# A change to a kernel

A Trainium2 kernel in Tile for eight cores. Each change is traced through the code before it is run; then its result is given, and at the end why.

## The inputs

From the reference program:

~~~python
D_MODEL = 1024
BATCH = 1
SEQ = 512
DEPTH = 2
HEAD_DIM = 64
MIX_WIDTH = D_MODEL
FOURIER_WIDTH = MIX_WIDTH // 2
N_HEADS = (MIX_WIDTH - FOURIER_WIDTH) // HEAD_DIM
N_KV_HEADS = 2
KV_GROUP = N_HEADS // N_KV_HEADS
WINDOW = 128
BLOCK = 128
ROPE_THETA = 10000.0
D_FF = 2816
CONV_WIDTH = 3
EPS = 1e-6
Q_COLS = N_HEADS * HEAD_DIM
KV_COLS = N_KV_HEADS * HEAD_DIM
IN_COLS = FOURIER_WIDTH + Q_COLS + 2 * KV_COLS
kernel_name = "hybrid_fourier_swa_convffn_encoder"
_drawn_inputs = setup_float32
def setup_float32(seed: int = 0) -> dict:
    key = jax.random.key(0)
    ks = jax.random.split(key, 16)
    f32 = jnp.float32
    res_scale = (2.0 * DEPTH) ** -0.5
    def nrm(k, shape, scale):
        return jax.random.normal(k, shape, f32) * scale
    return {
        "x": nrm(ks[0], (BATCH, SEQ, D_MODEL), 1.0),
        "norm1": 1.0 + nrm(ks[1], (DEPTH, D_MODEL), 0.02),
        "w_in": nrm(ks[2], (DEPTH, D_MODEL, IN_COLS), D_MODEL ** -0.5),
        "w_fourier": nrm(ks[3], (DEPTH, FOURIER_WIDTH, FOURIER_WIDTH), FOURIER_WIDTH ** -0.5),
        "b_fourier": nrm(ks[4], (DEPTH, FOURIER_WIDTH), 0.02),
        "q_norm": 1.0 + nrm(ks[5], (DEPTH, HEAD_DIM), 0.02),
        "k_norm": 1.0 + nrm(ks[6], (DEPTH, HEAD_DIM), 0.02),
        "sink": nrm(ks[7], (DEPTH, N_HEADS), 0.5),
        "g_fourier_out": 1.0 + nrm(ks[8], (DEPTH, FOURIER_WIDTH), 0.02),
        "g_attn_out": 1.0 + nrm(ks[9], (DEPTH, Q_COLS), 0.02),
        "w_o": nrm(ks[10], (DEPTH, MIX_WIDTH, D_MODEL), MIX_WIDTH ** -0.5 * res_scale),
        "norm2": 1.0 + nrm(ks[11], (DEPTH, D_MODEL), 0.02),
        "w_up": nrm(ks[12], (DEPTH, D_MODEL, 2 * D_FF), D_MODEL ** -0.5),
        "conv_w": nrm(ks[13], (DEPTH, CONV_WIDTH, 2 * D_FF), CONV_WIDTH ** -0.5),
        "conv_b": nrm(ks[14], (DEPTH, 2 * D_FF), 0.02),
        "w_down": nrm(ks[15], (DEPTH, D_FF, D_MODEL), D_FF ** -0.5 * res_scale),
    }
def setup_float32(seed=0):
    import zlib
    import numpy as np
    out = dict(_drawn_inputs(seed))
    spreads = {}
    factors = {'norm1': 3.169,
     'b_fourier': 3.3,
     'q_norm': 6.724,
     'k_norm': 7.362,
     'sink': 8.0,
     'g_fourier_out': 6.714,
     'g_attn_out': 5.834,
     'norm2': 5.515,
     'conv_b': 5.217}
    for name, (base, spread) in spreads.items():
        noise = np.random.default_rng([zlib.crc32(name.encode()), seed]).standard_normal(out[name].shape)
        drawn = base * np.exp(spread * noise) if base else spread * noise
        out[name] = __import__('jax').numpy.asarray(drawn.astype(out[name].dtype))
    for name, factor in factors.items():
        out[name] = (out[name] * factor).astype(out[name].dtype)
    return out
def setup_inputs():
    return {k: jnp.asarray(v).astype(jnp.bfloat16) for k, v in setup_float32(0).items()}
~~~

## The kernel

This version passes the check below. Lines that stand in the diff are not repeated here, as marked.

~~~python
import numpy as np
import ml_dtypes
import concourse.bass as bass
from concourse import mybir
# ... lines 5 to 10 stand in the diff
GROUPS = [list(range(8))]
NEG = -60000.0
def input_shard_spec():
    return {"w_down": (None, ALL, None)}
def _tok(r, f):
    return 32 * r + f if f < 32 else 256 + 32 * r + (f - 32)
def _consts():
    bf = ml_dtypes.bfloat16
    n = 512
    own = np.array([[_tok(r, f) for f in range(64)] for r in range(8)])
    gtok = np.array([[[_tok(r, 4 * p + g) for g in range(4)] for p in range(16)] for r in range(8)]).reshape(128, 4)
    idx = np.arange(n)
    ang = 2.0 * np.pi * ((idx[:, None] * idx[None, :]) % n) / n
    C = np.cos(ang) / np.sqrt(n)
    S = np.sin(ang) / np.sqrt(n)
    dft = np.stack([C, -S], 0).reshape(2, 4, 128, n).transpose(2, 0, 1, 3)
    seq = np.zeros((8, 128, 4, 2, 64), np.float32)
    for r in range(8):
        seq[r, :, :, 0, :] = C[gtok][:, :, own[r]]
        seq[r, :, :, 1, :] = S[gtok][:, :, own[r]]
    d = 64
    inv = 1.0 / (10000.0 ** (np.arange(0, d, 2, dtype=np.float32) / d))
    a = own[:, None, :].astype(np.float32) * inv[None, :, None]
    cos = np.cos(a)
    sin = np.sin(a)
    cos64 = np.concatenate([cos, cos], 1)
    sin64 = np.concatenate([-sin, sin], 1)
    rope = np.stack([np.concatenate([cos64, cos64], 1), np.concatenate([sin64, sin64], 1)], 2)
    natural = own.reshape(-1)
    maskT = np.where(np.abs(own[:, :, None] - natural[None, None, :]) <= 128, 0.0, NEG)
    perm = np.zeros((128, 128))
    for i in range(128):
        j = i + 32 if (i % 64) < 32 else i - 32
        perm[j, i] = 1.0
    blk = np.zeros((128, 128))
# ... lines 46 to 65 stand in the diff
    K = {k: nc.inline_tensor(v, name="cst_" + k) for k, v in _consts().items()}
    out = outs[0]
    pid = nc.sync.partition_id()
    from contextlib import ExitStack
    with ExitStack() as st:
        cp = st.enter_context(tc.sbuf_pool(name="const", bufs=1))
        wp = st.enter_context(tc.sbuf_pool(name="wts", bufs=1))
        ap = st.enter_context(tc.sbuf_pool(name="act", bufs=1))
        tp = st.enter_context(tc.sbuf_pool(name="tmp", bufs=1))
        tq = st.enter_context(tc.sbuf_pool(name="tmp2", bufs=2))
        ps = st.enter_context(tc.psum_pool(name="ps", bufs=2))
# ... lines 77 to 125 stand in the diff
                    in_=ins["w_o"][l, 512 + 256 * hh:768 + 256 * hh, :].rearrange("(i d) c -> d i c", d=64))
        def load_ffn(l):
            wu_ = ins["w_up"][l].rearrange("(k p) f -> p k f", p=128)
            for gv in range(2):
                dma(out=W[l]["up"][:, :, gv, :], in_=wu_[:, :, bass.ds(pid * 352 + 2816 * gv, 352)])
# ... lines 131 to 225 stand in the diff
            s = next(semi)
            inc = cc.remote_dma_broadcast_einops(dst, src, remote_sem=s, **kw)
# ... lines 228 to 283 stand in the diff
                    nc.tensor.matmul(psz[:, c, :], uvg[l][:, g, 128 * c:128 * c + 128], seq[:, g, :],
                                     start=(g == 0), stop=(g == 3))
            zt = tp.tile([128, 4, 128], BF, name="zt")
            nc.scalar.copy(zt[:], psz[:])
            psf = psum([128, 4, 64], F32, "b")
            for m in range(4):
                for c in range(4):
                    for cs in range(2):
                        nc.tensor.matmul(psf[:, m, :], dft[:, cs, c, 128 * m:128 * m + 128],
                                         zt[:, c, 64 * cs:64 * cs + 64], start=(c == 0 and cs == 0),
                                         stop=(c == 3 and cs == 1))
            fb = tp.tile([128, 4, 64], BF, name="fb")
# ... lines 296 to 305 stand in the diff
                for c in range(4):
                    nc.tensor.matmul(pso[:, m, :], w["of"][:, c, 128 * m:128 * m + 128], yfn[:, c, :],
                                     start=(c == 0), stop=(c == 3))
            xf = ap.tile([128, 8, 64], F32, name="xf")
            nc.vector.tensor_tensor(xf[:], xT[:], pso[:], ALU.add)
            mx = tp.tile([128, 4], F32, name="mx")
            mb = tp.tile([128, 4], BF, name="mb")
            D = tp.tile([128, 4, 128], BF, name="D")
            for hh in range(2):
# ... lines 315 to 321 stand in the diff
            nc.vector.tensor_tensor(D[:], eye.unsqueeze(1).to_broadcast([128, 4, 128]),
# ... lines 323 to 354 stand in the diff
                for c in range(4):
                    nc.tensor.matmul(pso[:, m, :], w["oa"][:, c, 128 * m:128 * m + 128], yan[:, c, :],
                                     start=(c == 0), stop=(c == 3))
# ... lines 358 to 365 stand in the diff
            for j in range(3):
                sz = 128 if j < 2 else 96
                cv = []
                for gv in range(2):
                    pu = psum([128, 512])
# ... lines 371 to 383 stand in the diff
                nc.scalar.activation(sg[0:sz, :], cv[0][0:sz, :], ACTF.Silu)
# ... lines 385 to 390 stand in the diff
                    sz = 128 if j < 2 else 96
                    nc.tensor.matmul(pd[:], w["dn"][0:sz, j, 128 * m:128 * m + 128], acts[j][0:sz, :],
                                     start=(j == 0), stop=(j == 2))
                dst = dp[l][:].rearrange("p s m (h f) -> p m h s f", h=2)[:, m]
                src = pd[:].rearrange("p (h s f) -> p h s f", h=2, s=8)
                if m % 2:
                    nc.vector.tensor_copy(dst, src)
                else:
                    nc.scalar.copy(dst, src)
            bcast(dg[l][:], dp[l][:].rearrange("p s m f -> p s (m f)"), rearrange="R p S c -> S p R c")
            px = psum([128, 512])
            for r in range(8):
                nc.tensor.matmul(px[:], eye, dg[l][:, r, :], start=(r == 0), stop=(r == 7))
            xT = ap.tile([128, 8, 64], F32, name=f"xT{l + 1}")
            nc.vector.tensor_tensor(xT[:], x2[:], px[:].rearrange("p (a b) -> p a b", a=8), ALU.add)
        xb = ap.tile([128, 8, 64], BF, name="xb")
        nc.vector.tensor_copy(xb[:], xT[:])
        po = psum([64, 1024], BF)
        for k in range(8):
            nc.tensor.transpose(po[:, 128 * k:128 * k + 128], xb[:, k, :], eye)
        ob = ap.tile([64, 1024], BF, name="ob")
        nc.vector.tensor_copy(ob[:], po[:])
        bcast(og, ob[:], repeat="R p (a c) -> S (a p) R c", sizes={"a": 2})
        for h in range(2):
            for a in range(2):
                nc.sync.dma_start(out=out[0, 256 * h:256 * h + 256, 512 * a:512 * a + 512].rearrange("(r f) c -> f r c", f=32),
                                  in_=og[64 * a + 32 * h:64 * a + 32 * h + 32, :, :])
~~~

## The check

Each version is built for the chip and then run in the instruction-level simulator with its race detector on. The run must end, and the outputs must be finite and agree with the reference within bounds. A version can fail by a data race, a semaphore race, a deadlock, NaN or inf, wrong values, a read of memory that it has not written, or a refusal by the build. The simulator fills memory that was never written with NaN and refuses most reads of bytes that still belong to an earlier tile. Tile gives a tile its slot at its first write; tiles of one tag take their slots in the order in which the code first writes them, while other ready work may be reordered; a deadlock over slots is found when the kernel is built.

## Change 1, to the kernel above

~~~diff
--- before.py
+++ after.py
@@ -5,6 +5,7 @@
 BF = mybir.dt.bfloat16
 HF = mybir.dt.float16
 F32 = mybir.dt.float32
+I32 = mybir.dt.int32
 ACTF = mybir.ActivationFunctionType
 ALU = mybir.AluOpType
 ALL = ("core_a", "core_b", "hbm")
@@ -46,20 +47,34 @@
     blk[:64, :64] = 1.0 / 64
     blk[64:, 64:] = 1.0 / 64
     eye = np.eye(128)
-    E0 = np.zeros((128, 128))
-    E0[:, 64:] = 1.0
-    E1 = np.zeros((128, 128))
-    E1[:, :64] = 1.0
-    mats = np.stack([eye, perm, blk, np.full((128, 128), 1.0), np.full((128, 128), 1.0 / 1024),
-                     np.full((128, 128), 1.0 / 512), E0, E1], 1)
-    irep = 60000.0 * np.tile(np.eye(64), (1, 4))
+    dup = np.zeros((128, 128))
+    swp = np.zeros((128, 128))
+    epsm = np.zeros((128, 128), np.float32)
+    hi = np.float32(ml_dtypes.bfloat16(1e-6))
+    epsm[0, :] = hi
+    epsm[1, :] = 1e-6 - hi
+    for i in range(128):
+        dup[i % 64, i] = 1.0
+        swp[(i % 64 + 32) % 64, i] = 1.0
+    mats = np.stack([eye, np.full((128, 128), 1.0 / 1024), epsm, perm, blk, np.full((128, 128), 1.0),
+                     np.full((128, 128), 1.0 / 512), dup, swp], 1)
+    sel = np.zeros((128, 5, 128), np.float32)
+    bck = np.zeros((128, 5, 128), np.float32)
+    for j in range(5):
+        for hh in range(2):
+            sel[64 * hh:64 * hh + 64, j, 2 * j + hh] = 1.0 / 64
+            bck[2 * j + hh, j, 64 * hh:64 * hh + 64] = 1.0
+    irep = np.zeros((128, 2, 256), np.float32)
+    irep[64:, 0] = 60000.0 * np.tile(np.eye(64), (1, 4))
+    irep[:64, 1] = irep[64:, 0]
     return {
         "dft": dft.reshape(128, -1).astype(bf),
         "seq": seq.reshape(8 * 128, 512).astype(bf),
         "rope": rope.reshape(8 * 128, 128).astype(np.float32),
         "maskT": maskT.reshape(8 * 64, 512).astype(np.float16),
         "mats": mats.reshape(128, -1).astype(bf),
-        "irep": irep.astype(np.float16),
+        "irep": irep.reshape(128, -1).astype(np.float16),
+        "selb": np.concatenate([sel, bck], 1).reshape(128, -1).astype(np.float16),
     }
 def kernel(tc, ins, outs):
     nc = tc.nc
@@ -77,49 +92,41 @@
         def ct(shape, dt, name):
             return cp.tile(shape, dt, name=name)
         dma = nc.sync.dma_start
+        mats = ct([128, 9, 128], BF, "mats")
+        md = K["mats"][:, :].rearrange("p (a b) -> p a b", b=128)
+        nc.scalar.dma_start(out=mats[:, 0:3, :], in_=md[:, 0:3, :])
+        eye, one1k, epsm, perm, blk64, one1, one512, dupm, swpm = [mats[:, i, :] for i in range(9)]
+        prow1 = ct([16, 128], BF, "prow1")
+        nc.scalar.dma_start(out=prow1[:], in_=ins["norm1"][:, :].rearrange("l (k p) -> (l k) p", p=128))
         xr = ct([64, 1024], BF, "xr")
         x2d = ins["x"][0]
         for h in range(2):
             dma(out=xr[32 * h:32 * h + 32, :], in_=x2d[bass.ds(pid * 32 + 256 * h, 32), :])
-        mats = ct([128, 8, 128], BF, "mats")
-        dma(out=mats[:].rearrange("p a b -> p (a b)"), in_=K["mats"][:, :])
-        eye, perm, blk64, one1, one1k, one512, E0, E1 = [mats[:, i, :] for i in range(8)]
         prow = ct([128, 128], BF, "prow")
-        nc.vector.memset(prow[:], 0.0)
-        dma(out=prow[0:16, :], in_=ins["norm1"][:, :].rearrange("l (k p) -> (l k) p", p=128))
-        dma(out=prow[16:32, :], in_=ins["norm2"][:, :].rearrange("l (k p) -> (l k) p", p=128))
-        dma(out=prow[32:40, :], in_=ins["g_fourier_out"][:, :].rearrange("l (k p) -> (l k) p", p=128))
-        for l in range(2):
-            for hh in range(2):
-                dma(out=prow[40 + 4 * l:44 + 4 * l, 64 * hh:64 * hh + 64],
-                    in_=ins["g_attn_out"][l, 256 * hh:256 * hh + 256].rearrange("(i d) -> i d", d=64))
-        for l in range(2):
-            for qi, nm in enumerate(("q_norm", "k_norm")):
-                r0 = 48 + l * 4 + qi * 2
-                src = ins[nm][l:l + 1, :]
-                for hh in range(2):
-                    dma(out=prow[r0:r0 + 1, 64 * hh:64 * hh + 64], in_=src)
-                    dma(out=prow[r0 + 1:r0 + 2, 64 * hh:64 * hh + 32], in_=src[:, 32:64])
-                    dma(out=prow[r0 + 1:r0 + 2, 64 * hh + 32:64 * hh + 64], in_=src[:, 0:32])
+        nc.gpsimd.memset(prow[:], 0.0)
         W = [{}, {}]
         for l in range(2):
             W[l]["up"] = wp.tile([128, 8, 2, 352], BF, name=f"wup{l}")
             W[l]["dn"] = wp.tile([128, 3, 1024], BF, name=f"wdn{l}")
-        def load_in(l):
+        def load_kvq(l):
             W[l]["kv"] = wp.tile([128, 8, 256], BF, name="wkv")
-            W[l]["u"] = wp.tile([128, 8, 512], BF, name="wu")
             W[l]["q"] = wp.tile([128, 8, 512], BF, name="wq")
             wi = ins["w_in"][l].rearrange("(k p) c -> p k c", p=128)
             dma(out=W[l]["kv"][:], in_=wi[:, :, 1024:1280])
-            dma(out=W[l]["u"][:], in_=wi[:, :, 0:512])
             dma(out=W[l]["q"][:], in_=wi[:, :, 512:1024])
-        def load_mid(l):
+        def load_u(l):
+            W[l]["u"] = wp.tile([128, 8, 512], BF, name="wu")
+            dma(out=W[l]["u"][:], in_=ins["w_in"][l].rearrange("(k p) c -> p k c", p=128)[:, :, 0:512])
+        bfp = [ct([128, 512], BF, f"bfp{l}") for l in range(2)]
+        for l in range(2):
+            nc.gpsimd.memset(bfp[l][:], 0.0)
+        def load_f(l):
             W[l]["f"] = wp.tile([128, 4, 512], BF, name="wf")
+            dma(out=W[l]["f"][:], in_=ins["w_fourier"][l].rearrange("(k p) c -> p k c", p=128))
+            dma(out=bfp[l][0:1, :], in_=ins["b_fourier"][l:l + 1, :])
+        def load_o(l):
             W[l]["of"] = wp.tile([128, 4, 1024], BF, name="wof")
             W[l]["oa"] = wp.tile([128, 4, 1024], BF, name="woa")
-            W[l]["bf"] = wp.tile([1, 512], BF, name="bfr")
-            dma(out=W[l]["f"][:], in_=ins["w_fourier"][l].rearrange("(k p) c -> p k c", p=128))
-            dma(out=W[l]["bf"][:], in_=ins["b_fourier"][l:l + 1, :])
             dma(out=W[l]["of"][:], in_=ins["w_o"][l, 0:512, :].rearrange("(k p) c -> p k c", p=128))
             for hh in range(2):
                 dma(out=W[l]["oa"][64 * hh:64 * hh + 64],
@@ -131,95 +138,131 @@
             wd_ = ins["w_down"][l]
             dma(out=W[l]["dn"][:, 0:2, :], in_=wd_[0:256, :].rearrange("(j p) c -> p j c", p=128))
             dma(out=W[l]["dn"][0:96, 2, :], in_=wd_[256:352, :])
-        load_in(0)
+        load_kvq(0)
+        dma(out=mats[:, 3:9, :], in_=md[:, 3:9, :])
+        selb = ct([128, 10, 128], HF, "selb")
+        dma(out=selb[:].rearrange("p a b -> p (a b)"), in_=K["selb"][:, :])
+        dma(out=prow[48:50, 0:64], in_=ins["q_norm"][:, :])
+        dma(out=prow[50:52, 0:64], in_=ins["k_norm"][:, :])
         rope = ct([128, 2, 64], F32, "rope")
         dma(out=rope[:].rearrange("p a b -> p (a b)"), in_=K["rope"][bass.ds(pid * 128, 128), :])
+        load_u(0)
+        kkt = ct([128, 2, 2, 512], HF, "kkt")
+        kk = [[kkt[:, l, hh, :] for hh in range(2)] for l in range(2)]
+        qq = ct([128, 2, 4, 64], HF, "qq")
         seq = ct([128, 4, 128], BF, "seq")
         dma(out=seq[:].rearrange("p a b -> p (a b)"), in_=K["seq"][bass.ds(pid * 128, 128), :])
-        kk, qq = [], []
-        for l in range(2):
-            kk.append([ct([128, 512], HF, f"kk{l}{hh}") for hh in range(2)])
-        qq = [ct([128, 4, 64], HF, f"qq{hh}") for hh in range(2)]
+        dma(out=qq[:].rearrange("p h a b -> p (h a b)"), in_=K["irep"][:, :])
         for hh in range(2):
             o = slice(64 - 64 * hh, 128 - 64 * hh)
-            dma(out=qq[hh][o].rearrange("p a b -> p (a b)"), in_=K["irep"][:, :])
             for l in range(2):
-                dma(out=kk[l][hh][o], in_=K["maskT"][bass.ds(pid * 64, 64), :])
+                dma(out=kkt[o, l, hh, :], in_=K["maskT"][bass.ds(pid * 64, 64), :])
         dft = ct([128, 2, 4, 512], BF, "dft")
         dma(out=dft[:].rearrange("p a b c -> p (a b c)"), in_=K["dft"][:, :])
+        load_f(0)
+        dma(out=prow[32:40, :], in_=ins["g_fourier_out"][:, :].rearrange("l (k p) -> (l k) p", p=128))
         sinkb = ct([128, 16], BF, "sinkb")
+        sk = ins["sink"].tensor if hasattr(ins["sink"], "tensor") else ins["sink"]
         for i2 in range(2):
-            dma(out=sinkb[64 * i2:64 * i2 + 64, 0:8],
-                in_=ins["sink"][:, :].rearrange("l (hp i) -> i (l hp)", i=2)[i2:i2 + 1, :].to_broadcast([64, 8])
-                if False else bass.AP(tensor=ins["sink"].tensor if hasattr(ins["sink"], "tensor") else ins["sink"],
-                                      offset=i2, ap=[[0, 64], [2, 8]]))
-        load_mid(0)
-        crow = ct([128, 128], BF, "crow")
-        nc.vector.memset(crow[:], 0.0)
+            dma(out=sinkb[64 * i2:64 * i2 + 64, 0:8], in_=bass.AP(tensor=sk, offset=i2, ap=[[0, 64], [2, 8]]))
+        load_o(0)
         for l in range(2):
-            for gv in range(2):
-                for j in range(3):
-                    sz = 128 if j < 2 else 96
-                    r0 = ((l * 2 + gv) * 3 + j) * 4
-                    c0 = pid * 352 + (2816 * gv + 128 * j)
-                    dma(out=crow[r0:r0 + 3, 0:sz], in_=ins["conv_w"][l][:, bass.ds(c0, sz)])
-                    dma(out=crow[r0 + 3:r0 + 4, 0:sz], in_=ins["conv_b"][l:l + 1, bass.ds(c0, sz)])
+            for hh in range(2):
+                dma(out=prow[40 + 4 * l:44 + 4 * l, 64 * hh:64 * hh + 64],
+                    in_=ins["g_attn_out"][l, 256 * hh:256 * hh + 256].rearrange("(i d) -> i d", d=64))
+        dma(out=prow[16:32, :], in_=ins["norm2"][:, :].rearrange("l (k p) -> (l k) p", p=128))
+        crow = ct([8, 2, 352], BF, "crow")
+        dma(out=crow[0:6], in_=ins["conv_w"][:, :, :].rearrange("l t (g c) -> (l t) g c", g=2)[:, :, bass.ds(pid * 352, 352)])
+        dma(out=crow[6:8], in_=ins["conv_b"][:, :].rearrange("l (g c) -> l g c", g=2)[:, :, bass.ds(pid * 352, 352)])
         load_ffn(0)
         load_ffn(1)
-        epst = ct([128, 1], F32, "epst")
-        nc.vector.memset(epst[:], 1e-6)
-        ones1 = ct([1, 64], BF, "ones1")
-        nc.vector.memset(ones1[:], 1.0)
+        ones64 = ct([128, 64], BF, "ones64")
+        nc.vector.memset(ones64[:], 1.0)
+        dum = ct([128, 4], F32, "dum")
+        selb_eye = ct([128, 128], HF, "eyh")
+        nc.gpsimd.tensor_copy(selb_eye[:], eye)
         def psum(shape, dt=F32, tag="a"):
             return ps.tile(shape, dt, name="p" + tag, tag=tag)
         xT = ap.tile([128, 8, 64], F32, name="xT0")
+        pn_ = psum([128, 16], BF, "s")
+        nc.tensor.transpose(pn_[:], prow1[:], eye[0:16, 0:16])
+        par1 = ct([128, 16], F32, "par1")
+        nc.vector.tensor_copy(par1[:], pn_[:])
         pt = psum([128, 8, 64], BF)
         for k in range(8):
             nc.tensor.transpose(pt[:, k, :], xr[:, 128 * k:128 * k + 128], eye[0:64, 0:64])
         nc.vector.tensor_copy(xT[:], pt[:])
+        sinkf = ct([128, 8], F32, "sinkf")
         par = ct([128, 128], F32, "par")
-        pp_ = psum([128, 128], BF)
-        nc.tensor.transpose(pp_[:], prow[:], eye)
-        nc.vector.tensor_copy(par[:], pp_[:])
-        cpar = ct([128, 128], F32, "cpar")
-        pc_ = psum([128, 128], BF)
-        nc.tensor.transpose(pc_[:], crow[:], eye)
-        nc.vector.tensor_copy(cpar[:], pc_[:])
-        sinkf = ct([128, 8], F32, "sinkf")
-        nc.vector.tensor_copy(sinkf[:], sinkb[:, 0:8])
+        cpar = ct([128, 6, 8], F32, "cpar")
         ctab = ct([128, 2, 2, 2, 64], F32, "ctab")
-        for l in range(2):
-            for qi in range(2):
-                c0 = 48 + l * 4 + qi * 2
-                for cs in range(2):
-                    nc.vector.tensor_scalar(ctab[:, l, qi, cs, :], rope[:, cs, :], par[:, c0 + cs:c0 + cs + 1],
-                                            0.125 if qi == 0 else 1.0, ALU.mult, ALU.mult)
-        def rstd(pss, w, name):
-            lnv = tp.tile([128, w], F32, name="ln_" + name)
-            nc.scalar.activation(lnv[:], pss, ACTF.Ln, bias=epst[:, 0:1])
-            rs = tp.tile([128, w], F32, name="rs_" + name)
-            nc.scalar.activation(rs[:], lnv[:], ACTF.Exp, scale=-0.5)
-            return rs
-        def norm(src, nk, ones, g, hname):
+        def params_qk():
+            parq = ct([128, 128], BF, "parq")
+            pp_ = psum([128, 128], BF, "r")
+            nc.tensor.transpose(pp_[0:64, 0:32], prow[32:64, 0:64], eye[32:64, 32:64])
+            nc.scalar.copy(parq[0:64, 0:32], pp_[0:64, 0:32])
+            pq_ = psum([128, 2, 4], F32, "s")
+            for a_ in range(2):
+                nc.tensor.matmul(pq_[:, a_, :], (dupm, swpm)[a_][0:64, :], parq[0:64, 16:20], start=True, stop=True)
+            gq = ct([128, 2, 4], F32, "gq")
+            nc.scalar.copy(gq[:], pq_[:])
+            for l in range(2):
+                for qi in range(2):
+                    for cs in range(2):
+                        nc.gpsimd.tensor_scalar(ctab[:, l, qi, cs, :], rope[:, cs, :],
+                                                gq[:, cs, 2 * qi + l:2 * qi + l + 1],
+                                                0.125 if qi == 0 else 1.0, ALU.mult, ALU.mult)
+        def params_rest():
+            nc.gpsimd.tensor_copy(sinkf[:], sinkb[:, 0:8])
+            pp_ = psum([128, 128], BF, "r")
+            nc.tensor.transpose(pp_[:], prow[:], eye)
+            nc.scalar.copy(par[:], pp_[:])
+        def params_conv():
+            pc_ = psum([128, 6, 8], BF, "r")
+            for gv in range(2):
+                for j in range(3):
+                    sz = 128 if j < 2 else 96
+                    nc.tensor.transpose(pc_[0:sz, 3 * gv + j, :], crow[:, gv, 128 * j:128 * j + sz], eye[0:8, 0:8])
+            nc.scalar.copy(cpar[:], pc_[:])
+        def newton(pss, out_dt, name):
+            v = tp.tile([128, 64], F32, name="nv_" + name)
+            y = tp.tile([128, 64], F32, name="ny_" + name)
+            z = tp.tile([128, 64], out_dt, name="nz_" + name)
+            t = tp.tile([128, 64], F32, name="nt_" + name)
+            V = nc.vector
+            V.tensor_scalar(y[:].bitcast(I32), pss.bitcast(I32), -0.5, 1597463007.0, ALU.mult, ALU.add)
+            for it in range(2):
+                V.tensor_tensor(t[:], y[:], y[:], ALU.mult)
+                V.scalar_tensor_tensor(t[:], t[:], -0.5, pss, ALU.mult, ALU.mult)
+                V.scalar_tensor_tensor((z if it else y)[:], t[:], 1.5, y[:], ALU.add, ALU.mult)
+            return z
+        def norm(src, nk, ones, g, hname, sil=False):
             sq = tp.tile([128, nk, 64], BF, name="sq" + str(nk))
-            nc.scalar.activation(sq[:], src, ACTF.Square)
             pss = psum([128, 64], F32, "s")
+            nc.tensor.matmul(pss[:], epsm, ones64[:], start=True, stop=False)
+            hk = nk // 2
+            for e in range(2):
+                nc.scalar.activation(sq[:, hk * e:hk * e + hk], src[:, hk * e:hk * e + hk], ACTF.Square)
             for k in range(nk):
-                nc.tensor.matmul(pss[:], ones, sq[:, k, :], start=(k == 0), stop=(k == nk - 1))
+                nc.tensor.matmul(pss[:], ones, sq[:, k, :], start=False, stop=(k == nk - 1))
+            if sil:
+                nc.scalar.activation(dum[:, 0:1], sq[:, nk - 1, 0:1], ACTF.Silu)
             xg = tp.tile([128, nk, 64], F32, name="xg" + str(nk))
             nc.vector.tensor_tensor(xg[:], src, g.unsqueeze(2).to_broadcast([128, nk, 64]), ALU.mult)
-            rs = rstd(pss[:], 64, "n")
+            rs = newton(pss[:], F32, "n")
             h = ap.tile([128, nk, 64], HF, name=hname)
-            nc.vector.tensor_tensor(h[:], xg[:], rs[:].unsqueeze(1).to_broadcast([128, nk, 64]), ALU.mult)
+            for e in range(2):
+                sl = slice(hk * e, hk * e + hk)
+                nc.vector.tensor_tensor(h[:, sl], xg[:, sl], rs[:].unsqueeze(1).to_broadcast([128, hk, 64]), ALU.mult)
             return h
-        uvs = [ap.tile([64, 704], BF, name=f"uvs{l}") for l in range(2)]
-        uvg = [ap.tile([128, 4, 704], BF, name=f"uvg{l}") for l in range(2)]
+        uvs = [ap.tile([64, 642], BF, name=f"uvs{l}") for l in range(2)]
+        uvg = [ap.tile([128, 4, 642], BF, name=f"uvg{l}") for l in range(2)]
         ks = [ap.tile([128, 64], HF, name=f"ks{l}") for l in range(2)]
         hg = [ap.tile([128, 8, 8, 64], HF, name=f"hg{l}") for l in range(2)]
         dp = [ap.tile([128, 8, 8, 64], BF, name="dp")] * 2
         dg = [ap.tile([128, 8, 512], BF, name=f"dg{l}") for l in range(2)]
         og = dg[0][:]
-        shared = [t[:] for l in range(2) for t in (uvg[l], kk[l][0], kk[l][1], hg[l], dg[l])]
+        shared = [t for l in range(2) for t in (uvg[l][:], kk[l][0], kk[l][1], hg[l][:], dg[l][:])]
         cc = st.enter_context(tc.collective(replica_groups=GROUPS, shared_outs=shared, sems=11))
         semi = iter(cc.sems)
         def bcast(dst, src, **kw):
@@ -228,56 +271,64 @@
             cc.wait_inc(s, inc, acquire=[dst])
         for l in range(2):
             w = W[l]
-            nc.vector.memset(uvs[l][:, 576:640], 1.0)
-            h = norm(xT[:], 8, one1k, par[:, 8 * l:8 * l + 8], "h1")
-            def qk_chain(psx, n, qi, dst):
-                kb = tp.tile([128, n, 64], HF, name=f"kb{n}")
-                nc.vector.tensor_copy(kb[:], psx[:])
-                sq = tp.tile([128, n, 64], BF, name=f"ksq{n}")
-                nc.scalar.activation(sq[:], psx[:], ACTF.Square)
-                prot = psum([128, n, 64], F32, "r")
-                nc.tensor.matmul(prot[:].rearrange("p a b -> p (a b)"), perm, kb[:].rearrange("p a b -> p (a b)"),
-                                 start=True, stop=True)
-                pss = psum([128, n, 64], F32, "s")
-                nc.tensor.matmul(pss[:].rearrange("p a b -> p (a b)"), blk64, sq[:].rearrange("p a b -> p (a b)"),
-                                 start=True, stop=True)
-                rs = rstd(pss[:].rearrange("p a b -> p (a b)"), n * 64, f"qk{n}")
-                t1 = tp.tile([128, n, 64], F32, name=f"t1_{n}")
-                t2 = tp.tile([128, n, 64], F32, name=f"t2_{n}")
-                cb = [ctab[:, l, qi, cs, :].unsqueeze(1).to_broadcast([128, n, 64]) for cs in range(2)]
-                nc.vector.tensor_tensor(t1[:], psx[:], cb[0], ALU.mult)
-                nc.vector.tensor_tensor(t2[:], prot[:], cb[1], ALU.mult)
-                nc.vector.tensor_tensor(t1[:], t1[:], t2[:], ALU.add)
-                for dap, h0, h1 in dst:
-                    nc.vector.tensor_tensor(dap, t1[h0:h1].rearrange("p a b -> p (a b)"), rs[h0:h1], ALU.mult)
-            psk = psum([128, 1, 64])
+            uv65 = uvs[l][:, 512:642].rearrange("t (h c) -> t h c", h=2)
+            nc.gpsimd.memset(uv65[:, :, 64:65], 1.0)
+            h = norm(xT[:], 8, one1k, par1[:, 8 * l:8 * l + 8], "h1")
+            if l == 0:
+                params_qk()
+            psqk = psum([128, 5, 64])
             for k in range(8):
-                nc.tensor.matmul(psk[:, 0, :], w["kv"][:, k, 0:128], h[:, k, :], start=(k == 0), stop=(k == 7))
+                nc.tensor.matmul(psqk[:, 4, :], w["kv"][:, k, 0:128], h[:, k, :], start=(k == 0), stop=(k == 7))
+            for i in range(4):
+                for k in range(8):
+                    nc.tensor.matmul(psqk[:, i, :], w["q"][:, k, :].rearrange("p (hh i d) -> p i hh d", hh=2, i=4)[:, i],
+                                     h[:, k, :], start=(k == 0), stop=(k == 7))
+            kb = tp.tile([128, 5, 64], HF, name="kb")
+            nc.scalar.copy(kb[:], psqk[:])
+            sq5 = tp.tile([128, 5, 64], HF, name="sq5")
+            nc.scalar.activation(sq5[:], psqk[:], ACTF.Square)
+            psv = psum([64, 2, 64], F32, "b")
+            for k in range(8):
+                nc.tensor.matmul(psv[:].rearrange("t a b -> t (a b)"), h[:, k, :], w["kv"][:, k, 128:256],
+                                 start=(k == 0), stop=(k == 7))
             psu = psum([64, 512], F32, "b")
             for k in range(8):
                 nc.tensor.matmul(psu[:], h[:, k, :], w["u"][:, k, :], start=(k == 0), stop=(k == 7))
-            psv = psum([64, 128], F32, "b")
-            for k in range(8):
-                nc.tensor.matmul(psv[:], h[:, k, :], w["kv"][:, k, 128:256], start=(k == 0), stop=(k == 7))
-            nc.vector.tensor_copy(uvs[l][:, 0:512], psu[:])
-            nc.vector.tensor_copy(uvs[l][:, 512:576], psv[:, 0:64])
-            nc.vector.tensor_copy(uvs[l][:, 640:704], psv[:, 64:128])
-            bcast(uvg[l][:], uvs[l][:], repeat="R (p g) c -> S (R p) g c", sizes={"g": 4})
-            qk_chain(psk, 1, 1, [(ks[l][:], 0, 128)])
-            for hh in range(2):
-                hs = slice(64 * hh, 64 * hh + 64)
-                bcast(kk[l][hh][hs, :].rearrange("p (r f) -> p r f", r=8), ks[l][hs, :], repeat="R p f -> S p R f")
-            psq = psum([128, 4, 64])
-            for i in range(4):
-                for hh in range(2):
-                    for k in range(8):
-                        nc.tensor.matmul(psq[64 * hh:64 * hh + 64, i, :],
-                                         w["q"][:, k, 64 * (i + 4 * hh):64 * (i + 4 * hh) + 64], h[:, k, :],
-                                         start=(k == 0), stop=(k == 7))
-            qk_chain(psq, 4, 0, [(qq[hh][64 * hh:64 * hh + 64].rearrange("p a b -> p (a b)"), 64 * hh, 64 * hh + 64)
-                                 for hh in range(2)])
+            pss = psum([128, 64], F32, "s")
+            nc.tensor.matmul(pss[:], epsm, ones64[:], start=True, stop=False)
+            for i in range(5):
+                nc.tensor.matmul(pss[:], selb[:, i, :], sq5[:, i, :], start=False, stop=(i == 4))
+            prot = psum([128, 5, 64], F32, "r")
+            nc.tensor.matmul(prot[:].rearrange("p a b -> p (a b)"), perm, kb[:].rearrange("p a b -> p (a b)"),
+                             start=True, stop=True)
+            rqk = newton(pss[:], HF, "qk")
+            pbk = psum([128, 5, 64], F32, "s")
+            for i in (4, 0, 1, 2, 3):
+                nc.tensor.matmul(pbk[:, i, :], selb[:, 5 + i, :], rqk[:], start=True, stop=True)
+            t1 = tp.tile([128, 5, 64], F32, name="t1")
+            t2 = tp.tile([128, 5, 64], F32, name="t2")
+            for qi, sl, n in ((1, slice(4, 5), 1), (0, slice(0, 4), 4)):
+                cb = [ctab[:, l, qi, cs, :].unsqueeze(1).to_broadcast([128, n, 64]) for cs in range(2)]
+                nc.vector.tensor_tensor(t1[:, sl], kb[:, sl], cb[0], ALU.mult)
+                nc.vector.tensor_tensor(t2[:, sl], prot[:, sl], cb[1], ALU.mult)
+                nc.vector.tensor_tensor(t1[:, sl], t1[:, sl], t2[:, sl], ALU.add)
+                if qi == 1:
+                    nc.vector.tensor_tensor(ks[l][:], t1[:, 4, :], pbk[:, 4, :], ALU.mult)
+                    for hh in range(2):
+                        hs = slice(64 * hh, 64 * hh + 64)
+                        bcast(kk[l][hh][hs, :].rearrange("p (r f) -> p r f", r=8), ks[l][hs, :],
+                              repeat="R p f -> S p R f")
+                    nc.scalar.copy(uv65[:, :, 0:64], psv[:])
+                    nc.scalar.copy(uvs[l][:, 0:256], psu[:, 0:256])
+                    nc.vector.tensor_copy(uvs[l][:, 256:512], psu[:, 256:512])
+                    bcast(uvg[l][:], uvs[l][:], repeat="R (p g) c -> S (R p) g c", sizes={"g": 4})
+                else:
+                    for hh in range(2):
+                        hs = slice(64 * hh, 64 * hh + 64)
+                        nc.vector.tensor_tensor(qq[hs, hh], t1[hs, sl], pbk[hs, sl], ALU.mult)
             if l == 0:
-                load_in(1)
+                load_kvq(1)
+                load_u(1)
             psz = psum([128, 4, 128], F32, "b")
             for c in range(4):
                 for g in range(4):
@@ -296,10 +347,12 @@
             nc.scalar.copy(fb[:], psf[:])
             psy = psum([128, 4, 64], F32, "b")
             for m in range(4):
-                nc.tensor.matmul(psy[:, m, :], w["bf"][0:1, 128 * m:128 * m + 128], ones1[:], start=True, stop=False)
+                nc.tensor.matmul(psy[:, m, :], bfp[l][:, 128 * m:128 * m + 128], ones64[:], start=True, stop=False)
                 for c in range(4):
                     nc.tensor.matmul(psy[:, m, :], w["f"][:, c, 128 * m:128 * m + 128], fb[:, c, :],
                                      start=False, stop=(c == 3))
+            if l == 0:
+                params_rest()
             yfn = norm(psy[:], 4, one512, par[:, 32 + 4 * l:36 + 4 * l], "yfn")
             pso = psum([128, 8, 64], F32, "b")
             for m in range(8):
@@ -315,7 +368,7 @@
                 for p in range(2):
                     ix = 2 * hh + p
                     pS = psum([128, 512])
-                    nc.tensor.matmul(pS[:], qq[hh][:, 2 * p:2 * p + 2, :], kk[l][hh][:], start=True, stop=True)
+                    nc.tensor.matmul(pS[:], qq[:, hh, 2 * p:2 * p + 2, :], kk[l][hh], start=True, stop=True)
                     nc.vector.tensor_reduce(mx[:, ix:ix + 1], pS[:], mybir.AxisListType.X, ALU.max)
             nc.vector.tensor_tensor(mx[:], mx[:], sinkf[:, 4 * l:4 * l + 4], ALU.max)
             nc.vector.tensor_scalar(mb[:], mx[:], -1.0, None, ALU.mult)
@@ -323,32 +376,32 @@
                                     mb[:].unsqueeze(2).to_broadcast([128, 4, 128]), ALU.mult)
             es = tp.tile([128, 4], F32, name="es")
             nc.vector.tensor_tensor(es[:], sinkf[:, 4 * l:4 * l + 4], mb[:], ALU.add)
-            esb = tp.tile([128, 4], BF, name="esb")
-            nc.scalar.activation(esb[:], es[:], ACTF.Exp)
-            D2 = tp.tile([128, 4, 128], BF, name="D2")
-            nc.vector.tensor_tensor(D2[:], eye.unsqueeze(1).to_broadcast([128, 4, 128]),
-                                    esb[:].unsqueeze(2).to_broadcast([128, 4, 128]), ALU.mult)
+            nc.scalar.activation(es[:], es[:], ACTF.Exp)
             PT = [tp.tile([128, 512], BF, name=f"PT{g}") for g in range(4)]
             for g in range(4):
                 pT = psum([128, 512], F32, "a")
-                nc.tensor.matmul(pT[:], one1, D[:].rearrange("p a b -> p (a b)"), start=True, stop=False)
                 for hh in range(2):
                     nc.tensor.matmul(pT[:, 256 * hh:256 * hh + 256],
-                                     kk[l][hh][:].rearrange("p (q g) -> p g q", g=4)[:, g],
-                                     qq[hh][:].rearrange("p a b -> p (a b)"), start=False, stop=(hh == 1))
+                                     kk[l][hh].rearrange("p (q g) -> p g q", g=4)[:, g],
+                                     qq[:, hh].rearrange("p a b -> p (a b)"), start=(hh == 0), stop=False)
+                nc.tensor.matmul(pT[:], one1, D[:].rearrange("p a b -> p (a b)"), start=False, stop=True)
                 nc.scalar.activation(PT[g][:], pT[:], ACTF.Exp)
-            ya = tp.tile([128, 4, 64], F32, name="ya")
+            pY = psum([128, 2, 2, 65], F32, "b")
             for hh in range(2):
-                pY = psum([128, 256], F32, "b")
-                for g in range(4):
-                    nc.tensor.matmul(pY[:], uvg[l][:, g, 512 + 64 * hh:640 + 64 * hh],
-                                     PT[g][:, 256 * hh:256 * hh + 256], start=(g == 0), stop=False)
-                nc.tensor.matmul(pY[:], E1 if hh else E0, D2[:, 2 * hh:2 * hh + 2, :], start=False, stop=True)
-                yl, yh = 64 * hh, 64 * hh + 64
-                dl = 64 - yl
-                rec = tq.tile([128, 256], F32, name="rec")
-                nc.vector.reciprocal(rec[yl:yh, :], pY[dl:dl + 64, :])
-                nc.vector.tensor_tensor(ya[yl:yh].rearrange("p a b -> p (a b)"), pY[yl:yh, :], rec[yl:yh, :], ALU.mult)
+                for p in range(2):
+                    for g in range(4):
+                        nc.tensor.matmul(pY[:, p, hh, :], PT[g][:, 256 * hh + 128 * p:256 * hh + 128 * p + 128],
+                                         uvg[l][:, g, 512 + 65 * hh:577 + 65 * hh], start=(g == 0), stop=(g == 3))
+            den = tp.tile([128, 2, 2], F32, name="den")
+            nc.vector.tensor_tensor(den[:], pY[:, :, :, 64], es[:].rearrange("q (hh p) -> q p hh", p=2), ALU.add)
+            nc.vector.reciprocal(den[:], den[:])
+            yq = tp.tile([128, 2, 2, 64], HF, name="yq")
+            nc.vector.tensor_tensor(yq[:], pY[:, :, :, 0:64], den[:].unsqueeze(3).to_broadcast([128, 2, 2, 64]), ALU.mult)
+            ya = psum([128, 4, 64], HF, "r")
+            eyh = selb_eye[:]
+            for p in range(2):
+                nc.tensor.transpose(ya[:, 2 * p:2 * p + 2, :].rearrange("p a b -> p (a b)"),
+                                    yq[:, p].rearrange("q h d -> q (h d)"), eyh)
             yan = norm(ya[:], 4, one512, par[:, 40 + 4 * l:44 + 4 * l], "yan")
             pso = psum([128, 8, 64], F32, "b")
             for m in range(8):
@@ -358,8 +411,10 @@
             x2 = ap.tile([128, 8, 64], F32, name="x2")
             nc.vector.tensor_tensor(x2[:], xf[:], pso[:], ALU.add)
             if l == 0:
-                load_mid(1)
-            h2 = norm(x2[:], 8, one1k, par[:, 16 + 8 * l:24 + 8 * l], "h2")
+                load_f(1)
+                load_o(1)
+                params_conv()
+            h2 = norm(x2[:], 8, one1k, par[:, 16 + 8 * l:24 + 8 * l], "h2", sil=True)
             bcast(hg[l][:], h2[:], repeat="R p k f -> S p R k f")
             hv = hg[l][:].rearrange("p r k (h f) -> p k h r f", h=2)
             acts = []
@@ -371,13 +426,14 @@
                     for k in range(8):
                         nc.tensor.matmul(pu[0:sz, :], w["up"][:, k, gv, 128 * j:128 * j + sz], hv[:, k],
                                          start=(k == 0), stop=(k == 7))
-                    c0 = ((l * 2 + gv) * 3 + j) * 4
+                    cp_ = cpar[0:sz, 3 * gv + j, :]
+                    ctap = [cp_[:, 3 * l + t:3 * l + t + 1] for t in range(3)]
                     t = tq.tile([128, 512], F32, name="cv%d" % gv)
-                    nc.scalar.activation(t[0:sz, :], pu[0:sz, :], ACTF.Identity, bias=cpar[0:sz, c0 + 3:c0 + 4],
-                                         scale=cpar[0:sz, c0 + 1:c0 + 2])
-                    nc.vector.scalar_tensor_tensor(t[0:sz, 1:512], pu[0:sz, 0:511], cpar[0:sz, c0:c0 + 1],
+                    nc.scalar.activation(t[0:sz, :], pu[0:sz, :], ACTF.Identity, bias=cp_[:, 6 + l:7 + l],
+                                         scale=ctap[1])
+                    nc.vector.scalar_tensor_tensor(t[0:sz, 1:512], pu[0:sz, 0:511], ctap[0],
                                                    t[0:sz, 1:512], ALU.mult, ALU.add)
-                    nc.vector.scalar_tensor_tensor(t[0:sz, 0:511], pu[0:sz, 1:512], cpar[0:sz, c0 + 2:c0 + 3],
+                    nc.vector.scalar_tensor_tensor(t[0:sz, 0:511], pu[0:sz, 1:512], ctap[2],
                                                    t[0:sz, 0:511], ALU.mult, ALU.add)
                     cv.append(t)
                 sg = tq.tile([128, 512], F32, name="sg")
@@ -385,6 +441,7 @@
                 at = tp.tile([128, 512], BF, name=f"at{j}")
                 nc.gpsimd.tensor_tensor(at[0:sz, :], sg[0:sz, :], cv[1][0:sz, :], ALU.mult)
                 acts.append(at)
+            nc.scalar.activation(dum[0:96, 1:2], sg[0:96, 0:1], ACTF.Exp)
             for m in range(8):
                 pd = psum([128, 512], F32, "b")
                 for j in range(3):
~~~

### Trace

**Step 1. Hunks in order.**
- Imports: `I32` added.
- `_consts`: E0 and E1 go. `epsm`, `dup`, `swp` join `mats` (now 9 wide); `sel`/`bck` become `selb`; `irep` becomes [128, 2, 256].
- Loads: `prow1` split off, `prow` rows re-planned, `kkt` and `qq` merged into single tiles, `crow` becomes [8, 2, 352], `bfp` replaces `bfr`, load order changed.
- Parameters: `params_qk`, `params_rest`, `params_conv` use PSUM tags "r" and "s". `newton` replaces Ln/Exp, and `norm` gets an eps matmul.
- Exchange: `uvs`/`uvg` rows shrink to 642.
- Layer: q and k share `psqk`, `prot`, `pbk`; the broadcast order changes.
- Attention: order in `pT` reversed, `pY` transposed with 65 columns, `ya` becomes a PSUM tile of tag "r".
- Feed-forward: `cpar` is indexed [p, 3gv+j, row]; `dum` activations added.

**Step 2. PSUM budget.** Tags "a", "b", "r", "s" with `bufs=2` are 8 banks. The largest new tiles are `psqk`, `prot` and `pbk`, 5·64·4 = 1280 bytes; `pY` is 260·4 = 1040 bytes. Each fits one 2 KiB bank.

**Step 3. Is eps right?** `epsm` row 0 holds bf16(1e-6), row 1 the remainder. Against `ones64` the sum is 1e-6 in every row. In `norm` this matmul has `start=True` and later ones `start=False`, over the same 64 columns, so they add. In the q/k group, rows 10 to 127 hold only 1e-6. Newton gives about 1000 there, finite in fp16, and the zero rows of `bck` remove it.

**Step 4. Newton.** The seed is int(pss)·(−0.5) + 1597463007, computed in fp32 and written as int32. Rounding by some tens of units is harmless for a seed. Trip 0: t = y², t = −0.5·t·pss, y = (t+1.5)·y. Trip 1 writes `z`. Seed error of about 3.4% becomes about 0.2%, then a few 1e-6. Each instruction has at most one PSUM tensor input. `v` is never written or read.

**Step 5. Norm vectors for q and k.** `prow[48:50]` holds q_norm for both layers, `prow[50:52]` k_norm. Transposing rows 32..63 puts them in columns 16..19 of `parq`. `gq[:, cs, 2*qi + l]` selects q at l and k at 2+l. `dup` repeats the 64 values; `swp` gives entry (i+32) mod 64, the swap the old DMAs made. The copy is limited to `pp_[0:64, 0:32]`, exactly what the transpose wrote. The GpSimd writes of `ctab` read only SBUF.

**Step 6. q and k accumulation.** In `psqk` the groups run one after another: i=4, k 0..7; i=0; through i=3. Each `start` clears bits over the bank but leaves finished data, as the Trainium skill's PSUM page states. The rearranged `w["q"]` view gives columns (hh, d) for head i, so partition 64·hh+d, as before. `sel` puts head block (j, hh) in row 2j+hh; `bck` spreads it back.

**Step 7. Does `pT` lose a half?** hh=0 has `start=True` on columns 0:256 and clears the whole bank's bits. hh=1 with `start=False` finds clear bits and overwrites columns 256:512. The `one1` matmul then finds all bits set and adds. Correct.

**Step 8. Attention output.** `uv65` places v at 512+65·hh and a one at offset 64; the last slice is 577:642, inside 642. `PT` columns 256·hh+128·p give partition q = (i2, f), where `es` column 2·hh+p also lives. `den` and `yq` take one PSUM input each. Transposing `yq[:, p]` with an fp16 identity gives partitions (hh, d) and columns (i2, f), the old layout of `ya`; input and output are both fp16.

**Step 9. Broadcast semaphores.** Per layer: two kk, one uvg, one hg, one dg, so 5; twice is 10, plus the final one, 11. This matches `sems=11`. How `shared_outs` treats slices of one `kkt` tile is not shown.

**Step 10. Who writes `par`, `sinkf`, `bfp`?** `params_rest` runs in layer 0 before `yfn` and before attention read them. `bfp[l]` is zeroed, then row 0 loaded by `load_f(l)`, before its matmul. `par1` precedes h1.

**Step 11. The convolution table.** `crow` row 3l+t holds taps, row 6+l the bias, agreeing with `ctap` and `bias=cp_[:, 6 + l:7 + l]`. The question is coverage of `pc_ = psum([128, 6, 8], BF, "r")`. The loop writes `pc_[0:sz, 3 * gv + j, :]`:
- gv=0, j=0: partitions 0..127, slot 0. j=1: 0..127, slot 1.
- gv=0, j=2: sz=96, partitions 0..95, slot 2.
- gv=1, j=2: partitions 0..95, slot 5.

Partitions 96..127 of columns 2 and 5 (bytes 32..47 and 80..95) get no write. Could the transpose touch them? With 96 output partitions it covers exactly three quadrants, so no. No memset of `pc_` exists.

Then `nc.scalar.copy(cpar[:], pc_[:])` reads all 128 partitions and all six columns, the unwritten corner included.

**Step 12. What lies in that corner?** Tag "r" first writes run: `pp_` of `params_qk`, `prot`, `pp_` of `params_rest`, `ya`, `pc_`. With two slots the latter two before `pc_` are `pp_` (128 partitions, 256 bytes each) and `ya` (128 partitions, 512 bytes). Whichever slot `pc_` takes, the corner carries an earlier tile's bytes. That the consumers read only `cpar[0:sz, ...]` makes the values harmless, but the copy itself reads bytes still belonging to an earlier tile, which the check refuses.

**Step 13. Remaining places.** `sg[0:96]` in the last activation is written by j=2's Silu with sz=96. `load_kvq(1)`, `load_u(1)`, `load_f(1)` and `load_o(1)` are issued after layer 0's reads of those tiles. `qq` is wholly loaded with `irep` (identity in the half opposite to hh, zero elsewhere), and then the other half is overwritten.

**Step 14. Weighing.** Arithmetic, banks, semaphore counts and slot order hold where printed. The `cpar` copy is met in layer 0 on every schedule, before any output, and is expected to be refused as a read of another tile's data. The remaining doubt is whether the simulator's tracking reaches those 32 partitions, or a builder refusal comes sooner.

Verdict before the run: it reads memory that it has not written, or goes out of bounds (chance of passing: 12 in 100).

### Result

The version was refused by the build.

~~~text
AssertionError: matmul: the stationary operand (lhsT) lowers to [[4096, 128], [256, 2], [1, 64]], which must be a [K, M] pattern with exactly one free dimension (got 3 dims including the partition dim); slice or rearrange lhsT so its free dims merge (the compiler back end: "RHS AP can only have one free dimension")
~~~

## Trying a fix

The message refuses a stationary operand of three dims. Step 4096 is the 8·512 row of `wq`; `[256, 2]` and `[1, 64]` are hh and d of `w["q"][:, k, :].rearrange("p (hh i d) -> p i hh d", hh=2, i=4)[:, i]`. For one i the halves lie 256 columns apart, so hh and d cannot merge. The change set this off by replacing two 64-column matmuls per k with one. A repair needs one free dimension: a contiguous 64-column slice per hh, written to partitions 64·hh onward of `psqk`. This leaves the weight load alone. Other printed stationary operands merge into one free dimension. Separately, steps 11 and 12 found `nc.scalar.copy(cpar[:], pc_[:])` reading partitions 96..127 of slots 2 and 5, which no transpose writes; copying `[0:sz]` per slot mends that.

~~~diff
--- before.py
+++ after.py
@@ -224,5 +224,5 @@
                     sz = 128 if j < 2 else 96
                     nc.tensor.transpose(pc_[0:sz, 3 * gv + j, :], crow[:, gv, 128 * j:128 * j + sz], eye[0:8, 0:8])
-            nc.scalar.copy(cpar[:], pc_[:])
+                    nc.scalar.copy(cpar[0:sz, 3 * gv + j, :], pc_[0:sz, 3 * gv + j, :])
         def newton(pss, out_dt, name):
             v = tp.tile([128, 64], F32, name="nv_" + name)
@@ -281,7 +281,9 @@
                 nc.tensor.matmul(psqk[:, 4, :], w["kv"][:, k, 0:128], h[:, k, :], start=(k == 0), stop=(k == 7))
             for i in range(4):
-                for k in range(8):
-                    nc.tensor.matmul(psqk[:, i, :], w["q"][:, k, :].rearrange("p (hh i d) -> p i hh d", hh=2, i=4)[:, i],
-                                     h[:, k, :], start=(k == 0), stop=(k == 7))
+                for hh in range(2):
+                    for k in range(8):
+                        nc.tensor.matmul(psqk[64 * hh:64 * hh + 64, i, :],
+                                         w["q"][:, k, 64 * (i + 4 * hh):64 * (i + 4 * hh) + 64], h[:, k, :],
+                                         start=(k == 0), stop=(k == 7))
             kb = tp.tile([128, 5, 64], HF, name="kb")
             nc.scalar.copy(kb[:], psqk[:])
~~~

Each q matmul now has a contiguous 64-column stationary operand and the half-partition output that the passing kernel used. Groups run one after another, and each `start` clears bits only in its own quadrants, leaving finished columns. The table copies cover exactly what the transposes write and what `cp_` reads. No tile or semaphore is added. Open risks are later refusals the build had not reached: slices of `kkt` in `shared_outs`, the bitcast seed of `newton`, or the unused tile `v`. Chance of passing: 57 in 100.

The patched version passed the check.

The run confirms that the two hunks together pass; it was not run on a chip. The q hunk cures the refusal by giving a legal operand. It gives up the merged full-width projection: 32 q matmuls a layer become 64, while the shared `psqk` tile and the rest of the change stay. The q hunk was never run alone, so the run does not prove that the single copy would have been refused.

## Why change 1 failed

The deciding rule comes from the build's message: a plain matmul's lhsT (no DoubleRow `perf_mode`) has exactly one free dimension once its dims are merged. Before the change the slices per `hh` were contiguous, which kept them within it. The second slip falls under the check's rule that refuses most reads of bytes still belonging to an earlier tile; the full-height transpose of `crow` had covered everything that its copy read.

On a chip. The build refuses this version, so no program exists and nothing reaches a chip.

The trace in hindsight. Step 6 met the line and checked only which columns it selects: "The rearranged `w["q"]` view gives columns (hh, d) for head i". Its legality as lhsT was assumed, although the strides could be computed from `hh=2, i=4`, and the removed lines sliced per `hh`.

Steps 11 and 12 recount the unwritten corner of `pc_` correctly, and the patched version no longer reads it. Whether the check would have refused that read next was not run. Step 14 places the copy correctly, in layer 0; what was wrong is its expectation, and the verdict, that this copy would be what fails. The build refused the q projection first, an outcome that Step 14 left open only as a remaining doubt.

Step 4 calls `v` unused, which is right. Step 9's unease about slices of `kkt` is answered by the patched version, which keeps them and passes.

To carry over. When a change feeds a matmul's lhsT from a rearranged or strided view, write out its steps and counts and check that the free dims merge into one; selecting the right columns is not enough.
